# A change to a kernel

A Trainium2 kernel in raw Bass. Each change is traced through the code before it is run; then its result is given, and at the end why.

## The inputs

From the reference program:

~~~python
D_MODEL = 1024
BATCH = 1
SEQ = 256
DEPTH = 2
PLE_DIM = 256
ROPE_THETA = 500000.0
NORM_EPS = 1e-6
Q_BLOCK = 128
DA_HEADS = 4
DA_DQK = 64
DA_DV = 2 * DA_DQK
DA_ROT = DA_DQK // 4
SSD_HEADS = 8
SSD_HEADDIM = 64
SSD_DINNER = SSD_HEADS * SSD_HEADDIM
SSD_GROUPS = 2
SSD_DSTATE = 128
SSD_CONV = 4
SSD_CHUNK = 128
SSD_CONV_DIM = SSD_DINNER + 2 * SSD_GROUPS * SSD_DSTATE
GLA_HEADS = 4
GLA_DK = 64
GLA_DV = 128
GLA_GATE_RANK = 16
GLA_GATE_NORMALIZER = 16.0
GLA_CHUNK = 64
DA_WIDTH = DA_HEADS * DA_DV
GLA_WIDTH = GLA_HEADS * GLA_DV
MIX_WIDTH = DA_WIDTH + SSD_DINNER + GLA_WIDTH
D_FF = -(-8 * D_MODEL // (3 * 256)) * 256
IN_SIZES = (
    DA_HEADS * 2 * DA_DQK,
    DA_HEADS * 2 * DA_DQK,
    DA_WIDTH,
    SSD_DINNER,
    SSD_CONV_DIM,
    SSD_HEADS,
    GLA_HEADS * GLA_DK,
    GLA_HEADS * GLA_DK,
    GLA_WIDTH,
    GLA_WIDTH,
    GLA_GATE_RANK,
)
IN_COLS = sum(IN_SIZES)
IN_SPLITS = tuple(int(v) for v in np.cumsum(IN_SIZES)[:-1])
DEPTH_2 = 1
def setup_inputs(seed=0):
    out = dict(first_inputs(seed))
    for name, value in second_inputs(seed + 1).items():
        if name != "x":
            out[name + "_2"] = value
    return out
def setup_inputs(seed=0):
    import zlib
    import numpy as np
    out = dict(_drawn_inputs(seed))
    spreads = {}
    factors = {'da_q_norm': 3.383,
     'da_k_norm': 4.221,
     'da_lambda_q1': 2.843,
     'da_sub_norm': 3.709,
     'ssd_norm': 2.718,
     'gla_b_gate': 5.251,
     'gla_norm': 3.696,
     'norm1_g_2': 3.499,
     'hg_lower_bounds_2': 3.283,
     'hg_norm_g_2': 5.91,
     'conv_b_2': 3.985,
     'lru_b_r_2': 8.0,
     'lru_b_i_2': 7.051,
     'norm2_g_2': 3.295,
     'b_group_2': 4.441,
     'b_router_2': 5.323,
     'final_g_2': 2.818}
    for name, (base, spread) in spreads.items():
        noise = np.random.default_rng([zlib.crc32(name.encode()), seed]).standard_normal(out[name].shape)
        drawn = base * np.exp(spread * noise) if base else spread * noise
        out[name] = __import__('jax').numpy.asarray(drawn.astype(out[name].dtype))
    for name, factor in factors.items():
        out[name] = (out[name] * factor).astype(out[name].dtype)
    return out
~~~

## The kernel

This version passes the check below. Parts that the changes do not touch are left out, as marked.

~~~python
import math
from contextlib import ExitStack
import concourse.bass as bass
from concourse import mybir
import numpy as np
F32 = mybir.dt.float32
I32 = mybir.dt.int32
ACT = mybir.ActivationFunctionType
ALU = mybir.AluOpType
AX = mybir.AxisListType
P = 128
D = 1024
KD = D // P
SEQ = 256
NT = SEQ // P
DEPTH = 2
EPS = 1e-6
SLOT = 4096
NB = 3
NPS = 8
DA_H, DQK, DV, ROT = 4, 64, 128, 16
ROPE_THETA = 500000.0
SSD_H, SSD_P, SSD_N, SSD_G, CONV = 8, 64, 128, 2, 4
GLA_H, GLA_DK, GLA_DV, GLA_C, GLA_RANK = 4, 64, 128, 64, 16
D_FF = 2816
KF = D_FF // P
MIX = 1536
KM = MIX // P
COL = dict(q=0, k=512, v=1024, z=1536, xbc=2048, dt=3072, gq=3080, gk=3336, gv=3592, gg=4104, lr=4616)
NM = 16
NTOK = NM + SEQ
HG_H = 4
LB = 8
NG, EPG = 4, 8
NE = NG * EPG
DE = 512
KE = DE // P
SL = 64
PAIRS = NE // 2
MAX_PASSES = SEQ // SL
LEVELS = [64, 32, 16, 8, 4, 2, 1]
LAYER_TILES = [
    ("n1", 4), ("q", 2), ("k", 2), ("lr", 1), ("dt", 1), ("xbc", 4), ("qkT", 4), ("v", 2), ("sc", 8), ("gqk", 2), ("xbT", 3),
    ("z", 2), ("at", 3), ("pv", 2), ("cumc", 1), ("cumb", 4), ("cb", 1), ("gv", 2), ("gk", 1), ("gg", 2), ("yd", 2), ("st", 1),
    ("yo", 1), ("keT", 1), ("gst", 3), ("gat", 2), ("go", 2),
    ("mixT", 6), ("wo", 4), ("n2", 4), ("ffn", KF), ("dn", 4), ("n3", 4), ("pT", 1), ("pg", 4), ("pp", 4),
]
N_LEVELS = len(LEVELS) + 1
UNITS = 12
UNITS_AFTER = [[0, 1], [2, 3], [4, 5], [6, 7], [8], [9], [10], [11]]
SECOND_TILES = (
    [("m1", 4), ("mm", 1), ("hf", 4), ("hq", 2), ("hi", 3), ("hog", 2), ("lx", 8), ("hkm", 1), ("hk0", 1), ("hsm", 1), ("hs0", 1)]
    + [tile for i in range(N_LEVELS) for tile in [(("lev", i), 2)] + [(("unit", u), 1) for u in UNITS_AFTER[i]]]
    + [("ho", 2), ("oaT", 2), ("lr_r", 8), ("lr_i", 8), ("ua", 4), ("ub", 4), ("wo2", 4), ("m2", 4), ("rt", 1), ("rk", 1)]
)
def number_tiles():
    first, n = {}, 0
    for name, count in [("cp", 2)]:
        first[name] = n
        n += count
    for layer in range(DEPTH):
        for name, count in LAYER_TILES:
            first[name, layer] = n
            n += count
    for name, count in SECOND_TILES:
        first[name] = n
        n += count
    return first, n
TILE, N_TILES = number_tiles()
ROWS1 = 58
# ... lines 71 to 77 left out
def lambda_init(layer):
    return 0.8 - 0.6 * math.exp(-0.3 * layer)
def first_loads(d, layer):
    w = d["w_in"][layer].rearrange("(k p) n -> p k n", p=P)
    T = lambda name: TILE[name, layer]
    out = []
    def cols(c0, n, tile):
        out.append(([(0, KD, n, w[:, :, c0:c0 + n])], ("full", tile)))
    cols(COL["q"], 512, T("q") + 1)
    cols(COL["k"], 512, T("k") + 1)
    out.append(([(0, KD, 16, w[:, :, COL["lr"]:COL["lr"] + 16]), (KD * 16, KD, 8, w[:, :, COL["dt"]:COL["dt"] + 8])],
                ("full", T("dt"))))
    cols(COL["xbc"], 512, T("xbc") + 1)
    cols(COL["xbc"] + 512, 512, T("xbc") + 3)
# ... lines 92 to 99 left out
    for f in range(KF // 2):
        out.append(([(0, KD, 256, g[:, :, 256 * f:256 * f + 256]), (2048, KD, 256, u[:, :, 256 * f:256 * f + 256])],
                    ("full", T("ffn") + 2 * f + 1)))
    rows(out, d["w_ffn_down"][layer], KF, T("dn") + 3)
    rows(out, d["ple_w_gate"][layer], KD, T("pg") + 3)
    rows(out, d["ple_w_proj"][layer], 2, T("pp") + 3)
    return out
def rows(out, w, k_chunks, last_tile):
    v = w.rearrange("(k p) n -> p k n", p=P)
    for k in range(0, k_chunks, 4):
        n = min(4, k_chunks - k)
        out.append(([(0, n, D, v[:, k:k + n, :])], ("full", last_tile) if k + n == k_chunks else ("used",)))
def second_loads(d):
    w = d["w_in_2"][0].rearrange("(k p) n -> p k n", p=P)
    out = []
    for c0, tile in ((512, TILE["hf"] + 3), (0, TILE["hq"] + 1), (1024, TILE["hi"] + 2), (1536, TILE["hog"] + 1),
                     (2048, TILE["lx"] + 3), (2560, TILE["lx"] + 7), *[(3072 + 512 * i, TILE["unit", 2 * i + 1]) for i in range(UNITS // 2)]):
        out.append(([(0, KD, 512, w[:, :, c0:c0 + 512])], ("full", tile)))
    r = [(0, LB, P, d["lru_w_r_2"][0].rearrange("n i j -> i n j")), (1024, LB, P, d["lru_w_i_2"][0].rearrange("n i j -> i n j"))]
    out.append((r, ("full", TILE["lr_i"] + 7)))
    rows(out, d["w_up_a_2"][0], 4, TILE["ua"] + 3)
    v = d["w_up_b_2"][0].rearrange("(k p) n -> p k n", p=P)
    out.append(([(0, 4, D, v[:, 0:4, :])], ("full", TILE["ub"] + 3)))
    out.append(([(0, 4, D, v[:, 4:8, :])], ("full", TILE["ub"] + 3)))
    rows(out, d["w_out_2"][0], KD, TILE["wo2"] + 3)
    return out
def program(nc, d, out):
    LOADS = first_loads(d, 0) + first_loads(d, 1) + second_loads(d)
    n, freed = 0, []
    for _, by in LOADS:
        if by[0] == "used":
            n += 1
            freed.append(("used", n))
        else:
            freed.append(by)
    N_LOADS = len(LOADS)
    full_at, filled = [], [0] * NB
    for c, (parts, _) in enumerate(LOADS):
        filled[c % NB] += 16 * len(parts)
        full_at.append(filled[c % NB])
    with ExitStack() as ctx:
        def sb(name, shape, dt=F32):
            return ctx.enter_context(nc.sbuf_tensor(name, shape, dt))
        sems = {}
        def sem(name):
            if name not in sems:
                sems[name] = ctx.enter_context(nc.semaphore(name))
            return sems[name]
        ring = sb("weights", [P, NB, SLOT])
        h = sb("h", [P, NT, D])
        hmeta = sb("h_meta", [P, D])
        xT = sb("xT", [P, KM, NTOK])
        xn = sb("xn", [P, NT, D])
        mix = sb("mix", [P, NT, MIX])
# ... lines 154 to 164 left out
        neg = sb("neg", [P, P])
        lev = sb("lev", [P, 8, P])
        xi = sb("xi", [P, P], I32)
        xs_ = sb("xs_", [P, P], I32)
# ... lines 169 to 183 left out
        arena = sb("arena", [P, 22400])
        psum = [ctx.enter_context(nc.psum_tensor(f"bank{i}", [P, 512], F32)) for i in range(NPS)]
        class Carve:
            def __init__(self, at):
                self.at = at
            def take(self, *shape):
                n = int(np.prod(shape))
                v = arena[:, self.at:self.at + n]
                self.at += n
                assert self.at <= 22400, self.at
                if len(shape) == 2:
                    v = v.rearrange("p (a b) -> p a b", a=shape[0])
                elif len(shape) == 3:
                    v = v.rearrange("p (a b c) -> p a b c", a=shape[0], b=shape[1])
                elif len(shape) == 4:
                    v = v.rearrange("p (a b c e) -> p a b c e", a=shape[0], b=shape[1], c=shape[2])
                return v
# ... lines 201 to 236 left out
        lx = c.take(KD, NTOK + CONV - 1)
# ... lines 238 to 241 left out
        R = c.at
# ... lines 243 to 246 left out
        G = c.take(HG_H, SEQ)
        ke0 = c.take(HG_H, P)
        acc = c.take(NT, HG_H, P)
        S = c.take(2, HG_H, P)
# ... lines 251 to 257 left out
        wlev = mflat[:, 0:1024].rearrange("p (a b) -> p a b", a=HG_H)
        qlev = mflat[:, 1024:2048].rearrange("p (a b) -> p a b", a=HG_H)
        klev = mflat[:, 2048:3072].rearrange("p (a b) -> p a b", a=HG_H)
        oaT = mflat[:, 0:1024].rearrange("p (a b) -> p a b", a=4)
# ... lines 262 to 277 left out
        def bc1v(layer, name):
            o, n = BC1[name]
            return bc[:, layer * NBC1 + o:layer * NBC1 + o + n]
        def bc2v(name):
            o, n = BC2[name]
            return bc[:, o:o + n]
        def slot(ch, k, n, off=0):
            return ring[:, ch % NB, off:off + k * n].rearrange("p (k n) -> p k n", k=k)
        class Counts:
            def __init__(self):
                self.seen = {}
            def next(self, name, by=1):
                self.seen[name] = self.seen.get(name, 0) + by
                return self.seen[name]
        def psum_full(tile):
            return sem(f"psum_full{tile % NPS}")
        def psum_free(tile):
            return sem(f"psum_free{tile % NPS}")
        def fills(tile):
            return tile // NPS + 1
        def chunk_full(ch):
            return sem(f"chunk_full{ch % NB}")
        block = ctx.enter_context(nc.Block())
        def pair_full(b):
            return sem(f"pair_full{b}")
        def pair_free(b):
            return sem(f"pair_free{b}")
        @block.sync
        def _(sp):
            sp.dma_start(h[:, :, :], d["x"][0].rearrange("(t p) n -> p t n", p=P)).then_inc(sem("x_loaded"), 16)
            for ch, (parts, _) in enumerate(LOADS):
# ... lines 309 to 314 left out
                for off, k, nn, src in parts:
                    sp.dma_start(slot(ch, k, nn, off), src).then_inc(sem(f"chunk_full{ch % NB}"), 16)
            wg = d["w_gate_2"][0].rearrange("e (k p) n -> e p k n", p=P)
            wu = d["w_up_2"][0].rearrange("e (k p) n -> e p k n", p=P)
            wd = d["w_down_2"][0].rearrange("e (k p) n -> e p k n", p=P)
            wsrc = [(wg, 0, KD), (wu, 0, KD), (wg, 1, KD), (wu, 1, KD), (wd, 0, KE), (wd, 1, KE)]
            def expert_load(pair, c6):
                src, odd, k = wsrc[c6]
                if isinstance(pair, int):
                    v = src[2 * pair + odd]
                else:
                    v = src[bass.ds(pair * 2 + odd, 1)].rearrange("e p k n -> (e p) k n")
                sp.dma_start(expert_slot[c6].rearrange("p (k n) -> p k n", k=k), v).then_inc(sem(f"expert_chunk{c6}"), 16)
            def pair_loads(n, pair):
                sp.wait_ge(pair_full(3), n)
                expert_load(pair, 0)
                expert_load(pair, 1)
                sp.wait_ge(pair_full(0), n * 2)
                expert_load(pair, 2)
                expert_load(pair, 3)
                sp.wait_ge(sem("down0_used"), n)
                expert_load(pair, 4)
                sp.wait_ge(pair_full(2), n * 2)
                expert_load(pair, 5)
# ... lines 339 to 360 left out
        def _(g):
# ... lines 362 to 385 left out
            def rsqrt(cols):
                g.wait_ge(sem("power_asked"), n.next("power_asked"))
                g.tensor_tensor(st2[:, 0:cols], st1[:, 0:cols], mhalf[:, 0:cols], ALU.pow).then_inc(sem("power_done"), 1)
# ... lines 389 to 408 left out
            g.dma_start(bc2v("brt"), d["b_router_2"][0].rearrange("g e -> (g e)").partition_broadcast(P)).then_inc(sem("late_rows_loaded"), 16)
            g.memset(lx[:, :, 0:CONV - 1], 0.0).then_inc(sem("zeros"), 1)
            rsqrt(3)
            for i in range(len(LEVELS)):
                g.wait_ge(sem("w_ready"), n.next("w_ready"))
                if i:
                    g.wait_ge(psum_full(TILE["lev", i - 1] + 1), fills(TILE["lev", i - 1] + 1))
                else:
                    g.wait_ge(sem("h_norm"), n.next("h_norm"))
                g.tensor_tensor(klev, kT[:, :, NM:NTOK], wlev, ALU.mult).then_inc(sem("klev_ready"), 1)
            rsqrt(8)
            rsqrt(2)
# ... lines 421 to 424 left out
        def _(pe):
            n = Counts()
            mm = nc.tensor.matmul
            def claim(tile):
                if tile >= NPS:
                    pe.wait_ge(psum_free(tile - NPS), fills(tile - NPS))
                return psum[tile % NPS]
            def tokens_out(tile, ch, t0=NM):
                pe.wait_ge(chunk_full(ch), full_at[ch])
                w = slot(ch, KD, 512)
                for t in range(NT):
                    b = claim(tile + t)
                    for k in range(KD):
                        ins = mm(b[:, :], xT[:, k, t0 + P * t:t0 + P * t + P], w[:, k, :], start=(k == 0), stop=(k == KD - 1))
                    ins.then_inc(psum_full(tile + t), 1)
            def channels_out(tile, ch, n0, nt, per):
                pe.wait_ge(chunk_full(ch), full_at[ch])
                w = slot(ch, KD, 512)
                for m in range(4):
                    b = claim(tile + m // per)
                    o = (m % per) * nt
                    for k in range(KD):
                        ins = mm(b[:, o:o + nt], w[:, k, P * m:P * m + P], xT[:, k, n0:n0 + nt], start=(k == 0), stop=(k == KD - 1))
                    if m % per == per - 1:
                        ins.then_inc(psum_full(tile + m // per), 1)
            def transposes(tile, src, cols, q=P):
                b = claim(tile)
                for j, at in enumerate(cols):
                    ins = nc.tensor.transpose(b[:, q * j:q * j + q], src[0:q, at:at + P], ident[0:q, 0:q])
                ins.then_inc(psum_full(tile), 1)
            def norm_turns(tile, src):
                for t in range(NT):
                    for half in range(2):
                        transposes(tile + 2 * t + half, src[:, t, :], [512 * half + P * j for j in range(4)])
            def rows_out(tile, ch, k_chunks, lhs, mark):
                banks = [claim(tile + i) for i in range(4)]
                for k in range(k_chunks):
                    if k % 4 == 0:
                        pe.wait_ge(chunk_full(ch), full_at[ch])
                    kn = min(4, k_chunks - (k - k % 4))
                    w = slot(ch, kn, D)
# ... lines 466 to 482 left out
            for layer in range(DEPTH):
                T = lambda name: TILE[name, layer]
# ... lines 485 to 489 left out
                tokens_out(T("k"), ch + 1)
                pe.wait_ge(chunk_full(ch + 2), full_at[ch + 2])
                b = claim(T("lr"))
                w = slot(ch + 2, KD, 16)
# ... lines 494 to 640 left out
                for f in range(KF):
                    if f % 2 == 0:
                        pe.wait_ge(chunk_full(ch + f // 2), full_at[ch + f // 2])
                    b = claim(T("ffn") + f)
                    for q in range(2):
# ... lines 646 to 673 left out
            for i in range(5):
                pe.wait_ge(psum_free(TILE["m1"] + i), fills(TILE["m1"] + i))
            channels_out(TILE["hf"], ch, 0, NTOK, 1)
            channels_out(TILE["hq"], ch + 1, NM, SEQ, 2)
            tokens_out(TILE["hi"], ch + 2)
            b = claim(TILE["hi"] + 2)
            w = slot(ch + 2, KD, 512)
            for k in range(KD):
                ins = mm(b[0:NM, :], xT[:, k, 0:NM], w[:, k, :], start=(k == 0), stop=(k == KD - 1))
            ins.then_inc(psum_full(TILE["hi"] + 2), 1)
            tokens_out(TILE["hog"], ch + 3)
            channels_out(TILE["lx"], ch + 4, 0, NTOK, 1)
            channels_out(TILE["lx"] + 4, ch + 5, 0, NTOK, 1)
            pe.wait_ge(sem("ke_ready"), n.next("ke_ready"))
            b = claim(TILE["hkm"])
# ... lines 689 to 694 left out
            ins.then_inc(psum_full(TILE["hk0"]), 1)
            pe.wait_ge(psum_free(TILE["hkm"]), fills(TILE["hkm"]))
            pe.wait_ge(psum_free(TILE["hk0"]), fills(TILE["hk0"]))
            b = claim(TILE["hsm"])
            kem = wlev[0:NM, :, 0:P]
            for hh in range(HG_H):
                ins = mm(b[:, P * hh:P * hh + P], kem[:, hh, :], vt[0:NM, 2, P * hh:P * hh + P], start=True, stop=True)
            ins.then_inc(psum_full(TILE["hsm"]), 1)
            b = claim(TILE["hs0"])
            for hh in range(HG_H):
                ins = mm(b[:, P * hh:P * hh + P], ke0[:, hh, :], vt[:, 0, P * hh:P * hh + P], start=True, stop=True)
            ins.then_inc(psum_full(TILE["hs0"]), 1)
            for i in range(N_LEVELS):
                if i < len(LEVELS):
                    pe.wait_ge(sem("klev_ready"), n.next("klev_ready"))
                    pe.wait_ge(sem("qlev_ready"), n.next("qlev_ready"))
                    ka, qa = klev, qlev
                else:
                    ka, qa = kT[:, :, NM:NTOK], qT
                for t in range(NT):
                    tile = TILE["lev", i] + t
                    b = claim(tile)
                    for hh in range(HG_H):
                        ins = mm(b[:, P * hh:P * hh + P], ka[:, hh, P * t:P * t + P], qa[:, hh, P * t:P * t + P], start=True, stop=True)
                    ins.then_inc(psum_full(tile), 1)
                for u in UNITS_AFTER[i]:
                    uc = ch + 6 + u // 2
                    pe.wait_ge(chunk_full(uc), full_at[uc])
                    b = claim(TILE["unit", u])
                    for m in range(2):
                        for k in range(KD):
                            ins = mm(b[:, 256 * m:256 * m + 256], slot(uc, KD, 512)[:, k, P * (2 * (u % 2) + m):P * (2 * (u % 2) + m) + P],
                                     xT[:, k, NM:NTOK], start=(k == 0), stop=(k == KD - 1))
                    ins.then_inc(psum_full(TILE["unit", u]), 1)
            ch += 12
            pe.wait_ge(sem("inter_ready"), n.next("inter_ready"))
            for t in range(NT):
                b = claim(TILE["ho"] + t)
                for hh in range(HG_H):
                    mm(b[:, P * hh:P * hh + P], qlev[:, hh, P * t:P * t + P], S[:, t, hh, :], start=True, stop=False)
                    ins = mm(b[:, P * hh:P * hh + P], acc[:, t, hh, :], vt[:, t, P * hh:P * hh + P], start=False, stop=True)
                ins.then_inc(psum_full(TILE["ho"] + t), 1)
            pe.wait_ge(sem("oa_ready"), n.next("oa_ready"))
            for t in range(NT):
                transposes(TILE["oaT"] + t, oa[:, t, :], [P * j for j in range(4)])
            pe.wait_ge(sem("xc_ready"), n.next("xc_ready"))
            pe.wait_ge(chunk_full(ch), full_at[ch])
            for i, name in enumerate(("lr_r", "lr_i")):
                w = slot(ch, LB, P, 1024 * i)
                for m in range(LB):
                    b = claim(TILE[name] + m)
                    mm(b[:, 0:NTOK], w[:, m, :], xc[:, m, :], start=True, stop=True).then_inc(psum_full(TILE[name] + m), 1)
            ch += 1
            for i in range(2):
                pe.wait_ge(psum_free(TILE["oaT"] + i), fills(TILE["oaT"] + i))
            pe.wait_ge(chunk_full(ch), full_at[ch])
            for m in range(KD):
                b = claim(TILE["ua"] + m // 2)
                o = 256 * (m % 2)
                for k in range(4):
                    ins = mm(b[:, o:o + 256], slot(ch, 4, D)[:, k, P * m:P * m + P], oaT[:, k, :], start=(k == 0), stop=(k == 3))
                if m % 2:
                    ins.then_inc(psum_full(TILE["ua"] + m // 2), 1)
            pe.wait_ge(sem("lru_ready"), n.next("lru_ready"))
            pe.wait_ge(chunk_full(ch + 1), full_at[ch + 1])
            pe.wait_ge(chunk_full(ch + 2), full_at[ch + 2])
            for m in range(KD):
                b = claim(TILE["ub"] + m // 2)
                o = 256 * (m % 2)
                for k in range(KD):
                    ins = mm(b[:, o:o + 256], slot(ch + 1 + k // 4, 4, D)[:, k % 4, P * m:P * m + P], th[:, k, NM:NTOK], start=(k == 0), stop=(k == KD - 1))
                if m % 2:
                    ins.then_inc(psum_full(TILE["ub"] + m // 2), 1)
            ch += 3
            pe.wait_ge(sem("merged_ready"), n.next("merged_ready"))
            ch = rows_out(TILE["wo2"], ch, KD, lambda k, t: mTt[:, k, P * t:P * t + P], True)
            pe.wait_ge(sem("xn_ready"), n.next("xn_ready"))
            norm_turns(TILE["m2"], xn)
            for i in range(4):
                pe.wait_ge(psum_free(TILE["m2"] + i), fills(TILE["m2"] + i))
            pe.wait_ge(sem("route_weights_loaded"), 16 * 6)
            pe.wait_ge(sem("late_rows_loaded"), 16 * 5)
            b = claim(TILE["rt"])
            for t in range(NT):
                for k in range(KD):
                    ins = mm(b[:, 64 * t:64 * t + NG + NE], xT[:, k, NM + P * t:NM + P * t + P], wrt[:, k, :], start=(k == 0), stop=(k == KD - 1))
            ins.then_inc(psum_full(TILE["rt"]), 1)
            assert ch == N_LOADS, (ch, N_LOADS)
            pe.wait_ge(sem("chosen_ready"), n.next("chosen_ready"))
            b = claim(TILE["rk"])
            mm(b[:, 0:NE], tri[:, :], chosen[:, 0, :], start=True, stop=True)
            mm(b[:, NE:2 * NE], tri[:, :], chosen[:, 1, :], start=True, stop=False)
            mm(b[:, NE:2 * NE], ones[:, :], chosen[:, 0, :], start=False, stop=True)
            mm(b[:, 2 * NE:3 * NE], ones[:, :], chosen[:, 0, :], start=True, stop=False)
            mm(b[:, 2 * NE:3 * NE], ones[:, :], chosen[:, 1, :], start=False, stop=True).then_inc(psum_full(TILE["rk"]), 1)
            for i in range(NPS):
                pe.wait_ge(psum_free(N_TILES - NPS + i), fills(N_TILES - NPS + i))
            def sum_up(start=False):
                for q in range(4):
                    t, half = divmod(q, 2)
                    ins = mm(psum[4 + q][:, :], pickT[:, P * t:P * t + P], yE[:, 512 * half:512 * half + 512],
                             start=start, stop=True, skip_group_check=True)
                return ins
            def pair(n):
                pe.wait_ge(sem("pick_ready"), n + 1)
# ... lines 800 to 852 left out
        def _(act):
            n = Counts()
            def copy(dst, tile, src, func=ACT.Copy, **kw):
                act.wait_ge(psum_full(tile), fills(tile))
                act.activation(dst, src, func, **kw).then_inc(psum_free(tile), 1)
# ... lines 858 to 887 left out
            for layer in range(DEPTH):
                T = lambda name: TILE[name, layer]
                def tokens(name, col, func=ACT.Copy):
                    for t in range(NT):
                        copy(tm[:, t, col:col + 512], T(name) + t, psum[(T(name) + t) % NPS][:, :], func)
# ... lines 893 to 909 left out
                act.wait_ge(sem("act_step"), n.next("act_step"))
                act.activation(s8[:, 6:8, 0:8], s8[:, 6:8, 0:8], ACT.Exp, scale=-1.0).then_inc(sem("act_step"), 1)
                act.wait_ge(sem("act_step"), n.next("act_step"))
                act.activation(s8[:, 6:8, 0:8], s8[:, 6:8, 0:8], ACT.Ln, bias=1.0).then_inc(sem("softplus_ln"), 1)
                act.activation(s8[:, 8, 0:8], bc1v(layer, "alog"), ACT.Exp).then_inc(sem("softplus_ln"), 1)
                act.wait_ge(sem("lam_dots"), n.next("lam_dots"))
                act.activation(s8[:, 4, 0:2], s8[:, 5, 0:2], ACT.Exp).then_inc(sem("lam_exp"), 1)
                tokens("v", 1024)
                for t in range(NT):
                    act.wait_ge(sem("scores_ready"), n.next("scores_ready"))
                    act.activation(sc[t], sc[t], ACT.Exp).then_inc(sem("exp_done"), 1)
                for i in range(2):
                    b = psum[(T("gqk") + i) % NPS]
                    copy(gqk[:, 2 * i:2 * i + 2, :], T("gqk") + i, b[:, :].rearrange("p (m t) -> p m t", m=2))
                tokens("z", 1536, ACT.Silu)
                act.wait_ge(sem("cum_ready"), n.next("cum_ready"))
                act.activation(s8[:, 13:15, 0:16], s8[:, 11:13, 0:16], ACT.Exp).then_inc(sem("cum_exp"), 1)
                for t in range(NT):
                    act.wait_ge(sem("seg_ready"), n.next("seg_ready"))
                    act.activation(decay[:, t], decay[:, t], ACT.Exp).then_inc(sem("decay_exp"), 1)
                tokens("gv", 2048)
                act.wait_ge(sem("gate_ready"), n.next("gate_ready"))
                act.activation(gtmp, gcum, ACT.Abs).then_inc(sem("act_step"), 1)
                act.wait_ge(sem("act_step"), n.next("act_step"))
                act.activation(gtmp, gtmp, ACT.Exp, scale=-1.0).then_inc(sem("act_step"), 1)
                act.wait_ge(sem("act_step"), n.next("act_step"))
                act.activation(gtmp, gtmp, ACT.Ln, bias=1.0).then_inc(sem("gate_ln"), 1)
# ... lines 937 to 940 left out
                act.activation(enb, gcum, ACT.Exp, scale=-1.0)
                act.activation(ke, gtmp, ACT.Exp).then_inc(sem("gla_exp"), 1)
                for t in range(NT):
                    for q in range(3):
# ... lines 945 to 953 left out
                for t in range(NT):
                    for half in range(2):
                        tile = T("n3") + 2 * t + half
                        copy(xT[:, 4 * half:4 * half + 4, NM + P * t:NM + P * t + P], tile,
                             psum[tile % NPS][:, :].rearrange("p (j t) -> p j t", j=4))
                copy(pT.rearrange("p a b -> p (a b)"), T("pT"), psum[T("pT") % NPS][:, :])
# ... lines 960 to 963 left out
            for m in range(4):
                copy(fT[:, m, :], TILE["hf"] + m, psum[(TILE["hf"] + m) % NPS][:, 0:NTOK])
            act.wait_ge(psum_free(TILE["hf"] + 3), fills(TILE["hf"] + 3))
            act.activation(kT, fT, ACT.Sigmoid, scale=-1.0).then_inc(sem("act_step"), 1)
# ... lines 968 to 980 left out
            act.wait_ge(sem("gend_ready"), n.next("gend_ready"))
            act.activation(fT[:, :, 0:NM], fT[:, :, 0:NM], ACT.Exp)
            act.activation(klev[:, :, 0:P], klev[:, :, 0:P], ACT.Exp).then_inc(sem("gend_exp"), 1)
            for m in range(KD):
                copy(lx[:, m, CONV - 1:], TILE["lx"] + m, psum[(TILE["lx"] + m) % NPS][:, 0:NTOK])
            copy(wlev[0:NM, :, 0:P], TILE["hkm"], psum[TILE["hkm"] % NPS][0:NM, :].rearrange("p (h d) -> p h d", h=4))
            copy(ke0, TILE["hk0"], psum[TILE["hk0"] % NPS][:, :].rearrange("p (h d) -> p h d", h=4))
            def copy_unit(u):
                dst, func = ((ly, ACT.Copy), (ga, ACT.Sigmoid), (gb, ACT.Sigmoid))[u // 4]
                copy(dst[:, 2 * (u % 4):2 * (u % 4) + 2, :], TILE["unit", u],
                     psum[TILE["unit", u] % NPS][:, :].rearrange("p (m t) -> p m t", m=2), func)
            for i in range(N_LEVELS):
                if i < len(LEVELS):
                    act.wait_ge(sem("diff_ready"), n.next("diff_ready"))
                    act.activation(wlev, wlev, ACT.Abs).then_inc(sem("act_step"), 1)
                    act.wait_ge(sem("act_step"), n.next("act_step"))
                    act.activation(wlev, wlev, ACT.Exp, scale=-1.0).then_inc(sem("w_ready"), 1)
                for u in UNITS_AFTER[i - 1] if i else ():
                    copy_unit(u)
            for u in UNITS_AFTER[-1]:
                copy_unit(u)
            act.wait_ge(sem("qexp_asked"), n.next("qexp_asked"))
            act.activation(wlev, G, ACT.Exp).then_inc(sem("qexp_done"), 1)
            act.wait_ge(sem("xc_ready"), n.next("xc_ready"))
            for name, dst, o in (("lr_r", ra, CP2["br"]), ("lr_i", iu, CP2["bi"])):
                for m in range(LB):
                    copy(dst[:, m, :], TILE[name] + m, psum[(TILE[name] + m) % NPS][:, 0:NTOK], ACT.Sigmoid, bias=cp2[:, o + m:o + m + 1])
            act.wait_ge(sem("lam_ready"), n.next("lam_ready"))
            act.activation(s8[:, 20, 0:8], cp2[:, 72:80], ACT.Abs).then_inc(sem("act_step"), 1)
            act.wait_ge(sem("act_step"), n.next("act_step"))
            act.activation(s8[:, 20, 0:8], s8[:, 20, 0:8], ACT.Exp, scale=-1.0).then_inc(sem("act_step"), 1)
            act.wait_ge(sem("act_step"), n.next("act_step"))
            act.activation(s8[:, 20, 0:8], s8[:, 20, 0:8], ACT.Ln, bias=1.0).then_inc(sem("lam_ln"), 1)
            act.wait_ge(sem("loga_ready"), n.next("loga_ready"))
            act.activation(th, ra, ACT.Tanh, scale=-1.0).then_inc(sem("act_step"), 1)
            act.wait_ge(sem("act_step"), n.next("act_step"))
            act.activation(ra, ra, ACT.Exp).then_inc(sem("a_ready"), 1)
            act.wait_ge(sem("gelu_asked"), n.next("gelu_asked"))
            act.activation(iu[:, :, NM:], iu[:, :, NM:], ACT.Tanh, scale=math.sqrt(2 / math.pi)).then_inc(sem("gelu_tanh"), 1)
            act.wait_ge(sem("sq_ready"), n.next("sq_ready"))
            act.activation(th, th, ACT.Sqrt).then_inc(sem("sq_done"), 1)
            act.wait_ge(sem("route_exp_asked"), n.next("route_exp_asked"))
            act.activation(s8[:, 2:4, 0:NG], s8[:, 2:4, 0:NG], ACT.Exp)
            act.activation(s8[:, 4, 0:2], s8[:, 4, 0:2], ACT.Exp).then_inc(sem("route_exp"), 1)
            act.wait_ge(sem("passes_ready"), 1)
            n_passes = act.value_load(passes[0:1, 0:1], min_val=1, max_val=MAX_PASSES)
            with act.Fori(0, n_passes) as turn:
                with act.Fori(0, PAIRS) as i:
                    n_ = turn * PAIRS + i
                    act.wait_ge(pair_full(1), n_ * 2 + 1)
                    act.activation(xsE[:, 4:8, :], psum[1][:, :].rearrange("p (k n) -> p k n", k=4), ACT.Copy).then_inc(pair_free(1), 1)
                    act.wait_ge(pair_full(3), n_ + 1)
                    act.activation(silE[:, 0, :], psum[3][:, 0:KE * SL], ACT.Silu).then_inc(sem("expert_silu"), 1)
                    act.wait_ge(pair_full(0), n_ * 2 + 2)
# ... lines 1035 to 1040 left out
        def _(v):
            n = Counts()
            TT, TS, STT = nc.vector.tensor_tensor, nc.vector.tensor_scalar, nc.vector.scalar_tensor_tensor
            def bank(tile):
                return psum[tile % NPS]
            def rsqrt(cols, width):
                TS(st1[:, 0:cols], st1[:, 0:cols], 1.0 / width, EPS, ALU.mult, ALU.add).then_inc(sem("power_asked"), 1)
                v.wait_ge(sem("power_done"), n.next("power_done"))
# ... lines 1049 to 1074 left out
            def norm_evac(tile, gain):
                for t in range(NT):
                    for half in range(2):
                        k = tile + 2 * t + half
                        v.wait_ge(psum_full(k), fills(k))
                        src = bank(k)[:, :].rearrange("p (j t) -> p j t", j=4)
                        dst = xT[:, 4 * half:4 * half + 4, NM + P * t:NM + P * t + P]
                        if gain is None:
                            nc.vector.tensor_copy(dst, src).then_inc(psum_free(k), 1)
                        else:
                            TT(dst, src, gain[:, 4 * half:4 * half + 4].unsqueeze(2).to_broadcast([P, 4, P]), ALU.mult).then_inc(psum_free(k), 1)
            def add_rows(tile):
                for i in range(4):
                    k = tile + i
                    dst = h[:, i // 2, 512 * (i % 2):512 * (i % 2) + 512]
                    v.wait_ge(psum_full(k), fills(k))
                    TT(dst, dst, bank(k)[:, :], ALU.add).then_inc(psum_free(k), 1)
                    v.wait_ge(psum_free(k), fills(k))
# ... lines 1093 to 1095 left out
            for layer in range(DEPTH):
                T = lambda name: TILE[name, layer]
# ... lines 1098 to 1100 left out
                if layer == 0:
# ... lines 1102 to 1109 left out
                    for i, b in enumerate(LEVELS):
                        TS(lev[:, i, :], xf[:, :], float(b), None, ALU.is_ge).then_inc(sem("dve_step"), 1)
                        v.wait_ge(sem("dve_step"), n.next("dve_step"))
                        STT(lev[:, i, :], xf[:, :], float(2 * b), lev[:, i, :], ALU.is_lt, ALU.mult).then_inc(sem("dve_step"), 1)
                        v.wait_ge(sem("dve_step"), n.next("dve_step"))
                    nc.vector.tensor_copy(lev[:, 7, :], ident[:, :]).then_inc(sem("dve_step"), 1)
                    v.wait_ge(sem("dve_step"), n.next("dve_step"))
                    v.wait_ge(sem("bc_loaded"), 16 * 27)
# ... lines 1118 to 1462 left out
            v.wait_ge(sem("dve_step"), n.next("dve_step"))
            TT(fT, fT, s8[:, 17, 0:4].unsqueeze(2).to_broadcast([P, 4, NTOK]), ALU.add).then_inc(sem("f_ready"), 1)
            v.wait_ge(sem("f_ready"), n.next("f_ready"))
            v.wait_ge(sem("f_ln"), n.next("f_ln"))
# ... lines 1467 to 1493 left out
            def level_diff(i):
                b2 = 2 * LEVELS[i]
                gv = g2.rearrange("p (n b) -> p n b", b=b2)
                TT(w2.rearrange("p (n b) -> p n b", b=b2), gv,
                          gv[:, :, b2 // 2 - 1:b2 // 2].to_broadcast([P, 1024 // b2, b2]), ALU.subtract).then_inc(sem("diff_ready"), 1)
                v.wait_ge(sem("diff_ready"), n.next("diff_ready"))
            level_diff(0)
            for i in range(len(LEVELS) + 1):
                if i < len(LEVELS):
                    v.wait_ge(sem("w_ready"), i + 1)
                    TT(qlev, qT, wlev, ALU.mult).then_inc(sem("qlev_ready"), 1)
                    v.wait_ge(sem("qlev_ready"), n.next("qlev_ready"))
                    v.wait_ge(sem("klev_ready"), i + 1)
# ... lines 1507 to 1522 left out
            v.sem_inc(sem("qexp_asked"), 1)
            v.wait_ge(sem("qexp_done"), n.next("qexp_done"))
            for hh in range(HG_H):
                STT(S[:, 1, hh, :], S[:, 0, hh, :], wlev[:, hh, P - 1:P], S[:, 1, hh, :], ALU.mult, ALU.add).then_inc(sem("dve_step"), 1)
                v.wait_ge(sem("dve_step"), n.next("dve_step"))
            TT(qlev, qT, wlev, ALU.mult).then_inc(sem("inter_ready"), 1)
            v.wait_ge(sem("inter_ready"), n.next("inter_ready"))
            for t in range(NT):
                k = TILE["ho"] + t
                v.wait_ge(psum_full(k), fills(k))
                nc.vector.tensor_copy(oa[:, t, :], bank(k)[:, :]).then_inc(psum_free(k), 1)
# ... lines 1534 to 1550 left out
            for t in range(NT):
                k = TILE["oaT"] + t
                v.wait_ge(psum_full(k), fills(k))
                nc.vector.tensor_copy(oaT[:, :, P * t:P * t + P], bank(k)[:, :].rearrange("p (j t) -> p j t", j=4)).then_inc(psum_free(k), 1)
            v.wait_ge(sem("zeros"), n.next("zeros"))
            for m in range(KD):
                TS(xc[:, m, :], lx[:, m, 0:NTOK], cp2[:, 16 + m:17 + m], cp2[:, 48 + m:49 + m], ALU.mult, ALU.add).then_inc(sem("dve_step"), 1)
                v.wait_ge(sem("dve_step"), n.next("dve_step"))
                for j in range(1, CONV):
                    STT(xc[:, m, :], lx[:, m, j:j + NTOK], cp2[:, 16 + 8 * j + m:17 + 8 * j + m], xc[:, m, :], ALU.mult, ALU.add).then_inc(sem("dve_step"), 1)
                    v.wait_ge(sem("dve_step"), n.next("dve_step"))
            v.sem_inc(sem("xc_ready"), 1)
# ... lines 1563 to 1565 left out
            lam8 = s8[:, 21, 0:8]
            TS(lam8, cp2[:, 72:80], -1.0, 0.0, ALU.mult, ALU.max).then_inc(sem("dve_step"), 1)
            v.wait_ge(sem("dve_step"), n.next("dve_step"))
            TT(lam8, lam8, s8[:, 20, 0:8], ALU.add).then_inc(sem("dve_step"), 1)
            v.wait_ge(sem("dve_step"), n.next("dve_step"))
            TS(lam8, lam8, -8.0, None, ALU.mult).then_inc(sem("dve_step"), 1)
            v.wait_ge(sem("dve_step"), n.next("dve_step"))
            TT(ra, ra, lam8.unsqueeze(2).to_broadcast([P, 8, NTOK]), ALU.mult).then_inc(sem("loga_ready"), 1)
            v.wait_ge(sem("loga_ready"), n.next("loga_ready"))
            TT(xc, xc, iu, ALU.mult).then_inc(sem("dve_step"), 1)
            v.wait_ge(sem("dve_step"), n.next("dve_step"))
            v.wait_ge(sem("a_ready"), n.next("a_ready"))
            iux = iu[:, :, NM:]
            TT(iux, ly, ly, ALU.mult).then_inc(sem("dve_step"), 1)
            v.wait_ge(sem("dve_step"), n.next("dve_step"))
            TS(iux, iux, 0.044715, 1.0, ALU.mult, ALU.add).then_inc(sem("dve_step"), 1)
            v.wait_ge(sem("dve_step"), n.next("dve_step"))
            TT(iux, iux, ly, ALU.mult).then_inc(sem("gelu_asked"), 1)
            v.wait_ge(sem("gelu_asked"), n.next("gelu_asked"))
            v.wait_ge(sem("gelu_tanh"), n.next("gelu_tanh"))
            STT(ly, iux, 1.0, ly, ALU.add, ALU.mult).then_inc(sem("dve_step"), 1)
            v.wait_ge(sem("dve_step"), n.next("dve_step"))
            TT(iu, ra, ra, ALU.mult).then_inc(sem("dve_step"), 1)
            v.wait_ge(sem("dve_step"), n.next("dve_step"))
            STT(th, iu, 1.0, th, ALU.add, ALU.mult).then_inc(sem("sq_ready"), 1)
            v.wait_ge(sem("sq_ready"), n.next("sq_ready"))
            v.wait_ge(sem("sq_done"), n.next("sq_done"))
            TT(xc, xc, th, ALU.mult).then_inc(sem("dve_step"), 1)
            v.wait_ge(sem("dve_step"), n.next("dve_step"))
            for m in range(KD):
                nc.vector.tensor_tensor_scan(th[:, m, :], ra[:, m, :], xc[:, m, :], 0.0, ALU.mult, ALU.add).then_inc(sem("dve_step"), 1)
                v.wait_ge(sem("dve_step"), n.next("dve_step"))
            STT(th[:, :, NM:], th[:, :, NM:], 0.5, ly, ALU.mult, ALU.mult).then_inc(sem("lru_ready"), 1)
            v.wait_ge(sem("lru_ready"), n.next("lru_ready"))
            for i in range(4):
                k = TILE["ua"] + i
                v.wait_ge(psum_full(k), fills(k))
                TT(ga[:, 2 * i:2 * i + 2, :], ga[:, 2 * i:2 * i + 2, :], bank(k)[:, :].rearrange("p (m t) -> p m t", m=2), ALU.mult).then_inc(psum_free(k), 1)
                v.wait_ge(psum_free(k), fills(k))
            for i in range(4):
                k = TILE["ub"] + i
                v.wait_ge(psum_full(k), fills(k))
                TT(gb[:, 2 * i:2 * i + 2, :], gb[:, 2 * i:2 * i + 2, :], bank(k)[:, :].rearrange("p (m t) -> p m t", m=2), ALU.mult).then_inc(psum_free(k), 1)
                v.wait_ge(psum_free(k), fills(k))
            TT(mTt, ga, gb, ALU.add).then_inc(sem("merged_ready"), 1)
            v.wait_ge(sem("merged_ready"), n.next("merged_ready"))
            add_rows(TILE["wo2"])
            norm_rows(gain_row=bc2v("n2"))
            norm_evac(TILE["m2"], None)
            k = TILE["rt"]
            v.wait_ge(psum_full(k), fills(k))
            lg = mflat[:, 0:72].rearrange("p (t e) -> p t e", t=2)
            bias = bc[:, 2560:2596].unsqueeze(1).to_broadcast([P, NT, NG + NE])
            TT(lg, bank(k)[:, 0:P].rearrange("p (t e) -> p t e", t=2)[:, :, 0:NG + NE], bias, ALU.add).then_inc(psum_free(k), 1)
            v.wait_ge(psum_free(k), fills(k))
# ... lines 1621 to 1626 left out
            def first_max(val, w, mx, hot, at):
                b3 = [P, NT, w]
                nc.vector.reduce_max(mx, val, axis=AX.X).then_inc(sem("dve_step"), 1)
                v.wait_ge(sem("dve_step"), n.next("dve_step"))
                TT(hot, val, mx.unsqueeze(2).to_broadcast(b3), ALU.is_equal).then_inc(sem("dve_step"), 1)
                v.wait_ge(sem("dve_step"), n.next("dve_step"))
                TT(hot, hot, iof[:, 0:w].unsqueeze(1).to_broadcast(b3), ALU.mult).then_inc(sem("dve_step"), 1)
                v.wait_ge(sem("dve_step"), n.next("dve_step"))
                nc.vector.tensor_reduce(at, hot, AX.X, ALU.min).then_inc(sem("dve_step"), 1)
                v.wait_ge(sem("dve_step"), n.next("dve_step"))
                TT(hot, iof[:, 0:w].unsqueeze(1).to_broadcast(b3), at.unsqueeze(2).to_broadcast(b3), ALU.is_equal).then_inc(sem("dve_step"), 1)
                v.wait_ge(sem("dve_step"), n.next("dve_step"))
# ... lines 1639 to 1652 left out
            m1, a1, h1 = s8[:, 5, 4:6], s8[:, 5, 6:8], s8[:, 13:15, 0:8]
            m2, a2, h2 = s8[:, 5, 8:10], s8[:, 5, 10:12], s8[:, 16:18, 0:8]
            first_max(sel, EPG, m1, h1, a1)
            STT(sel, h1, -3e38, sel, ALU.mult, ALU.add).then_inc(sem("dve_step"), 1)
            v.wait_ge(sem("dve_step"), n.next("dve_step"))
            first_max(sel, EPG, m2, h2, a2)
            TT(s8[:, 4, 0:2], m2, m1, ALU.subtract).then_inc(sem("route_exp_asked"), 1)
            v.wait_ge(sem("route_exp_asked"), n.next("route_exp_asked"))
            hs = s8[:, 19:21, 0:8]
# ... lines 1662 to 1734 left out
_INS = ['x', 'p', 'positions', 'attn_norm', 'w_in', 'da_q_norm', 'da_k_norm', 'da_lambda_q1', 'da_lambda_k1',
# ... lines 1736 to 1741 left out
def kernel(**inputs):
# ... lines 1743 to 1748 left out
    for name in _INS:
        a = _np.ascontiguousarray(inputs[name])
        arrays[f"in_{name}"] = a
        d[name] = nc.dram_tensor(f"in_{name}", a.shape, _mybir.dt.from_np(a.dtype), kind="ExternalInput").ap()
    out = nc.dram_tensor("out_0", (1, SEQ, D), _mybir.dt.float32, kind="ExternalOutput").ap()
# ... lines 1754 to 1757 left out
~~~

## The check

Each version is built for the chip and then run in the instruction-level simulator with its race detector on. The run must end, and the outputs must be finite and agree with the reference within bounds. A version can fail by a data race, a semaphore race, a deadlock, NaN or inf, wrong values, a read of memory that it has not written, or a refusal by the build. The simulator fills memory that was never written with NaN and refuses most reads of bytes that still belong to an earlier tile.

## Change 1, to the kernel above

~~~diff
--- before.py
+++ after.py
@@ -47,11 +47,15 @@
 ]
 N_LEVELS = len(LEVELS) + 1
 UNITS = 12
-UNITS_AFTER = [[0, 1], [2, 3], [4, 5], [6, 7], [8], [9], [10], [11]]
+UNITS_AFTER = [[0], [], [1], [], [2], [], [3], [4]]
+UNITS_NORM, UNITS_CONV, UNITS_LRU = [5, 6], [7, 8, 9], [10, 11]
+def unit_tiles(units):
+    return [(("unit", u), 1) for u in units]
 SECOND_TILES = (
     [("m1", 4), ("mm", 1), ("hf", 4), ("hq", 2), ("hi", 3), ("hog", 2), ("lx", 8), ("hkm", 1), ("hk0", 1), ("hsm", 1), ("hs0", 1)]
-    + [tile for i in range(N_LEVELS) for tile in [(("lev", i), 2)] + [(("unit", u), 1) for u in UNITS_AFTER[i]]]
-    + [("ho", 2), ("oaT", 2), ("lr_r", 8), ("lr_i", 8), ("ua", 4), ("ub", 4), ("wo2", 4), ("m2", 4), ("rt", 1), ("rk", 1)]
+    + [tile for i in range(N_LEVELS) for tile in [(("lev", i), 2)] + unit_tiles(UNITS_AFTER[i])]
+    + [("ho", 2)] + unit_tiles(UNITS_NORM) + [("oaT", 2)] + unit_tiles(UNITS_CONV) + [("lr_r", 8), ("lr_i", 8), ("ua", 4)]
+    + unit_tiles(UNITS_LRU) + [("ub", 4), ("wo2", 4), ("m2", 4), ("rt", 1), ("rk", 1)]
 )
 def number_tiles():
     first, n = {}, 0
@@ -113,11 +117,12 @@
     w = d["w_in_2"][0].rearrange("(k p) n -> p k n", p=P)
     out = []
     for c0, tile in ((512, TILE["hf"] + 3), (0, TILE["hq"] + 1), (1024, TILE["hi"] + 2), (1536, TILE["hog"] + 1),
-                     (2048, TILE["lx"] + 3), (2560, TILE["lx"] + 7), *[(3072 + 512 * i, TILE["unit", 2 * i + 1]) for i in range(UNITS // 2)]):
+                     (2048, TILE["lx"] + 3), (2560, TILE["lx"] + 7), *[(3072 + 512 * i, TILE["unit", 2 * i + 1]) for i in range(UNITS // 2 - 1)]):
         out.append(([(0, KD, 512, w[:, :, c0:c0 + 512])], ("full", tile)))
     r = [(0, LB, P, d["lru_w_r_2"][0].rearrange("n i j -> i n j")), (1024, LB, P, d["lru_w_i_2"][0].rearrange("n i j -> i n j"))]
     out.append((r, ("full", TILE["lr_i"] + 7)))
     rows(out, d["w_up_a_2"][0], 4, TILE["ua"] + 3)
+    out.append(([(0, KD, 512, w[:, :, 5632:6144])], ("full", TILE["unit", UNITS - 1])))
     v = d["w_up_b_2"][0].rearrange("(k p) n -> p k n", p=P)
     out.append(([(0, 4, D, v[:, 0:4, :])], ("full", TILE["ub"] + 3)))
     out.append(([(0, 4, D, v[:, 4:8, :])], ("full", TILE["ub"] + 3)))
@@ -704,6 +709,19 @@
             for hh in range(HG_H):
                 ins = mm(b[:, P * hh:P * hh + P], ke0[:, hh, :], vt[:, 0, P * hh:P * hh + P], start=True, stop=True)
             ins.then_inc(psum_full(TILE["hs0"]), 1)
+            unit_chunk = {u: ch + 6 + u // 2 for u in range(UNITS - 2)}
+            unit_chunk.update({u: ch + 6 + UNITS // 2 - 1 + 2 for u in UNITS_LRU})
+            ch += 6 + UNITS // 2 - 1
+            def units_out(units):
+                for u in units:
+                    uc = unit_chunk[u]
+                    pe.wait_ge(chunk_full(uc), full_at[uc])
+                    b = claim(TILE["unit", u])
+                    for m in range(2):
+                        for k in range(KD):
+                            ins = mm(b[:, 256 * m:256 * m + 256], slot(uc, KD, 512)[:, k, P * (2 * (u % 2) + m):P * (2 * (u % 2) + m) + P],
+                                     xT[:, k, NM:NTOK], start=(k == 0), stop=(k == KD - 1))
+                    ins.then_inc(psum_full(TILE["unit", u]), 1)
             for i in range(N_LEVELS):
                 if i < len(LEVELS):
                     pe.wait_ge(sem("klev_ready"), n.next("klev_ready"))
@@ -717,16 +735,7 @@
                     for hh in range(HG_H):
                         ins = mm(b[:, P * hh:P * hh + P], ka[:, hh, P * t:P * t + P], qa[:, hh, P * t:P * t + P], start=True, stop=True)
                     ins.then_inc(psum_full(tile), 1)
-                for u in UNITS_AFTER[i]:
-                    uc = ch + 6 + u // 2
-                    pe.wait_ge(chunk_full(uc), full_at[uc])
-                    b = claim(TILE["unit", u])
-                    for m in range(2):
-                        for k in range(KD):
-                            ins = mm(b[:, 256 * m:256 * m + 256], slot(uc, KD, 512)[:, k, P * (2 * (u % 2) + m):P * (2 * (u % 2) + m) + P],
-                                     xT[:, k, NM:NTOK], start=(k == 0), stop=(k == KD - 1))
-                    ins.then_inc(psum_full(TILE["unit", u]), 1)
-            ch += 12
+                units_out(UNITS_AFTER[i])
             pe.wait_ge(sem("inter_ready"), n.next("inter_ready"))
             for t in range(NT):
                 b = claim(TILE["ho"] + t)
@@ -734,9 +743,11 @@
                     mm(b[:, P * hh:P * hh + P], qlev[:, hh, P * t:P * t + P], S[:, t, hh, :], start=True, stop=False)
                     ins = mm(b[:, P * hh:P * hh + P], acc[:, t, hh, :], vt[:, t, P * hh:P * hh + P], start=False, stop=True)
                 ins.then_inc(psum_full(TILE["ho"] + t), 1)
+            units_out(UNITS_NORM)
             pe.wait_ge(sem("oa_ready"), n.next("oa_ready"))
             for t in range(NT):
                 transposes(TILE["oaT"] + t, oa[:, t, :], [P * j for j in range(4)])
+            units_out(UNITS_CONV)
             pe.wait_ge(sem("xc_ready"), n.next("xc_ready"))
             pe.wait_ge(chunk_full(ch), full_at[ch])
             for i, name in enumerate(("lr_r", "lr_i")):
@@ -755,6 +766,8 @@
                     ins = mm(b[:, o:o + 256], slot(ch, 4, D)[:, k, P * m:P * m + P], oaT[:, k, :], start=(k == 0), stop=(k == 3))
                 if m % 2:
                     ins.then_inc(psum_full(TILE["ua"] + m // 2), 1)
+            ch += 1
+            units_out(UNITS_LRU)
             pe.wait_ge(sem("lru_ready"), n.next("lru_ready"))
             pe.wait_ge(chunk_full(ch + 1), full_at[ch + 1])
             pe.wait_ge(chunk_full(ch + 2), full_at[ch + 2])
@@ -997,10 +1010,11 @@
                     act.activation(wlev, wlev, ACT.Exp, scale=-1.0).then_inc(sem("w_ready"), 1)
                 for u in UNITS_AFTER[i - 1] if i else ():
                     copy_unit(u)
-            for u in UNITS_AFTER[-1]:
+            for u in UNITS_AFTER[-1] + UNITS_NORM + UNITS_CONV:
+                if u == UNITS_NORM[0]:
+                    act.wait_ge(sem("qexp_asked"), n.next("qexp_asked"))
+                    act.activation(wlev, G, ACT.Exp).then_inc(sem("qexp_done"), 1)
                 copy_unit(u)
-            act.wait_ge(sem("qexp_asked"), n.next("qexp_asked"))
-            act.activation(wlev, G, ACT.Exp).then_inc(sem("qexp_done"), 1)
             act.wait_ge(sem("xc_ready"), n.next("xc_ready"))
             for name, dst, o in (("lr_r", ra, CP2["br"]), ("lr_i", iu, CP2["bi"])):
                 for m in range(LB):
@@ -1019,6 +1033,8 @@
             act.activation(iu[:, :, NM:], iu[:, :, NM:], ACT.Tanh, scale=math.sqrt(2 / math.pi)).then_inc(sem("gelu_tanh"), 1)
             act.wait_ge(sem("sq_ready"), n.next("sq_ready"))
             act.activation(th, th, ACT.Sqrt).then_inc(sem("sq_done"), 1)
+            for u in UNITS_LRU:
+                copy_unit(u)
             act.wait_ge(sem("route_exp_asked"), n.next("route_exp_asked"))
             act.activation(s8[:, 2:4, 0:NG], s8[:, 2:4, 0:NG], ACT.Exp)
             act.activation(s8[:, 4, 0:2], s8[:, 4, 0:2], ACT.Exp).then_inc(sem("route_exp"), 1)
@@ -1575,6 +1591,8 @@
             TT(xc, xc, iu, ALU.mult).then_inc(sem("dve_step"), 1)
             v.wait_ge(sem("dve_step"), n.next("dve_step"))
             v.wait_ge(sem("a_ready"), n.next("a_ready"))
+            for u in range(4):
+                v.wait_ge(psum_free(TILE["unit", u]), fills(TILE["unit", u]))
             iux = iu[:, :, NM:]
             TT(iux, ly, ly, ALU.mult).then_inc(sem("dve_step"), 1)
             v.wait_ge(sem("dve_step"), n.next("dve_step"))
@@ -1600,11 +1618,15 @@
             for i in range(4):
                 k = TILE["ua"] + i
                 v.wait_ge(psum_full(k), fills(k))
+                u = TILE["unit", 4 + i]
+                v.wait_ge(psum_free(u), fills(u))
                 TT(ga[:, 2 * i:2 * i + 2, :], ga[:, 2 * i:2 * i + 2, :], bank(k)[:, :].rearrange("p (m t) -> p m t", m=2), ALU.mult).then_inc(psum_free(k), 1)
                 v.wait_ge(psum_free(k), fills(k))
             for i in range(4):
                 k = TILE["ub"] + i
                 v.wait_ge(psum_full(k), fills(k))
+                u = TILE["unit", 8 + i]
+                v.wait_ge(psum_free(u), fills(u))
                 TT(gb[:, 2 * i:2 * i + 2, :], gb[:, 2 * i:2 * i + 2, :], bank(k)[:, :].rearrange("p (m t) -> p m t", m=2), ALU.mult).then_inc(psum_free(k), 1)
                 v.wait_ge(psum_free(k), fills(k))
             TT(mTt, ga, gb, ALU.add).then_inc(sem("merged_ready"), 1)
~~~

### Trace

1. Hunks in order.
 - Tables: `UNITS_AFTER` becomes `[[0], [], [1], [], [2], [], [3], [4]]`. Units 5-6 follow `ho`, 7-9 follow `oaT`, and 10-11 follow `ua`. This renumbers tiles, hence PSUM banks and `fills`.
 - `second_loads`: the chunk for units 10-11 moves behind `w_up_a_2`.
 - PE: `unit_chunk`, `units_out`, new `ch` arithmetic, and three new call sites. The unit loop inside the levels goes.
 - ACT: the `qexp` exchange now precedes unit 5's copy. Units 10-11 are copied after `sq_done`.
 - DVE: waits on `psum_free` of units 0-3, 4-7 and 8-11 before `ly`, `ga` and `gb` are read.

2. Tile numbers, relative to the first level tile as 0:
 - L0 0,1; u0 2; L1 3,4; L2 5,6; u1 7; L3 8,9; L4 10,11; u2 12; L5 13,14; L6 15,16; u3 17; L7 18,19; u4 20.
 - ho 21,22; u5 23; u6 24; oaT 25,26; u7-u9 27-29; lr_r 30-37; lr_i 38-45; ua 46-49; u10 50; u11 51; ub 52-55; wo2 56-59; m2 60-63; rt 64; rk 65.
 Every unit occurs once, so the total stays 66 and `N_TILES` is unchanged. The PE program visits tiles in exactly this order, so each bank's fill count matches `tile // NPS + 1`.

3. Chunks, with c the value of `ch` at `hf`. The load list is c..c+5 for hf to lx, c+6..c+10 for units 0-9, c+11 for lr, c+12 for ua, c+13 for units 10-11, c+14 and c+15 for ub, and c+16 and c+17 for wo2.
 On PE, `u: ch + 6 + u // 2` gives c+6..c+10, and `ch + 6 + UNITS // 2 - 1 + 2` gives c+13. `ch += 6 + UNITS // 2 - 1` gives c+11 for lr, the next `ch += 1` gives c+12 for ua, and the added one gives c+13. `slot(ch + 1 + k // 4, ...)` is then c+14 and c+15, and `ch += 3` gives c+16. The closing assert holds, since the number of loads is unchanged. The column start 5632 equals 3072 + 512*5, and `u % 2` still picks units 10 and 11 out of it.

4. Can a ring slot be refilled while a unit still reads it? SP's reuse wait (lines 309 to 314) is left out; the list it is given is printed. Chunk c+13 names `TILE["unit", 11]`, the last reader, and c+10 names unit 9. Each other unit chunk names its odd unit, which PE issues second. The Trainium skill's TensorE page states that matmuls start and complete in program order, so the odd unit's increment covers the even one. With three slots, c+13 follows c+10 (u9), c+14 follows c+11 (lr_i's last), c+15 follows c+12 (ua's last), and c+16 follows c+13 (u11). PE reaches each of those before it needs the dependent chunk, so there is no cycle through SP.

5. Does a bank claim block PE for ever during the levels? `claim` waits for the free of tile-8.
 - First trips: L2's second tile (6) needs hsm (-2), and u1 (7) needs hs0 (-1). The DVE lines that empty these are left out. Formerly tiles 6 and 7 were u2 and u3, issued straight after L1 and before L2, so their release could not depend on L2. They are now needed no earlier than after L1.
 - L3 (8,9) needs L0. L4 (10,11) needs u0 and L1's first tile. ACT copies u0 at i=1, after level 1's `w_ready`.
 - Middle: u2 (12) needs L1's second tile. L6 (15,16) needs u1, copied by ACT at i=3, and L3's first tile.
 - Last: u3 (17) needs L3's second tile, L7 (18,19) needs L4, and u4 (20) needs u2, copied at i=5.
 Formerly a level needed the level two back. The need is now older, so the level loop is less tight than before.

6. Does the moved `qexp` exchange form a cycle? ACT leaves the loop having copied u3 at i=7, then copies u4, which PE issues after L7 with no wait on `inter_ready`. At u5 it waits `qexp_asked`, writes `wlev`, and increments `qexp_done`. DVE then writes `qlev` and increments `inter_ready`; PE issues ho (needing L5), then u5 and u6 (needing L6). Only then does ACT need u5. Had ACT copied u5 first, `inter_ready` could not have come; the `if u == UNITS_NORM[0]` test runs once, ahead of that copy. DVE's `sem_inc(sem("qexp_asked"))` does not need any unit from u4 on.

7. Does ACT then stall with PE on oaT and the convolution? oaT (25,26) needs u3 and L7's first tile. PE waits `oa_ready`; part of DVE's work there is left out, but ACT's printed stream had no service between `qexp_done` and `xc_ready` before the change either. Units 7-9 (27-29) need L7's second tile, u4 and u5; the first is DVE's, the others ACT frees in order. ACT copies units 6-9 without needing DVE beyond `oa_ready`. DVE's convolution waits on no unit, so `xc_ready` comes. lr_r (30-37) needs ho's second tile, u5, u6, both oaT tiles and u7-u9, all freed by then.

8. Tail. ua needs lr_i 38-41, u10 and u11 need lr_i 42 and 43: all ACT copies that precede its `lam_ready` wait. PE issues u10 and u11 before waiting `lru_ready`, so ACT finds them full after `sq_done`. Could DVE's new waits block `sq_ready`? The wait ahead of the gelu covers units 0-3 only, freed long before. ub (52-55) needs lr_i 44,45 and ua 0,1; DVE frees ua after `lru_ready`, waiting on units 4-7, already copied. The ub loop waits on 8-11; the last two come from ACT, which at that point waits for nothing from DVE. wo2 (56-59) needs ua 2,3 and u10, u11. No cycle.

9. Data order. `ly` is written by u0-u3 and first read at `TT(iux, ly, ly, ...)`, behind the four new waits. `ga` pair i is unit 4+i and `gb` pair i is unit 8+i, per `u // 4` and `u % 4`; each product waits on exactly its unit. Those increments sit on the ACTIVATE itself, which the Trainium skill's PSUM page gives as a completion signal. Could a later fill's increment satisfy such a wait early? The next increment on that bank requires the next claim, which waits on this very release, so fills are ordered.

10. Moved reads of `xT`: units 5-11 now read `xT[:, k, NM:NTOK]` as late as after ua. The next printed writer is `norm_evac(TILE["m2"], None)`. It follows `mTt`, which follows `psum_free` of u11, itself after u11's matmuls. Carves of `oa`, `mTt` and `xc` are left out; `xT` has its own `sb` allocation. Can the later writes to `ly`, `ga`, `gb` damage an overlaid buffer? Formerly their contents already had to survive from the levels to the same final reads, so nothing else may use those bytes in between. `wlev` shares bytes with `oaT`, but its last write still precedes `inter_ready` and oaT.

11. Operand legality: the moved matmuls and activations keep their shapes and their two 256-column groups per bank, run one after the other. The second group's start clears bits, not the finished first half's data, by the Trainium skill's PSUM page.

12. Weighing: no fault was met. The riskiest access is the late read of `gb` for units 10-11, closed by `v.wait_ge(psum_free(u), fills(u))`; next is the `qexp` exchange, closed by its place before u5's copy. What remains is a hidden alias or wait in unprinted lines. The forecast is a pass.

Verdict before the run: it passes the check (chance of passing: 90 in 100).

### Result

The version passed the check.

## Why change 1 passed

A near version failed with a data race:

~~~text
RaceCondition: Single-core race (core 0)
READ(arena) without proper synchronization with prior op WRITE(arena) which is Activation instruction #280, but this READ is only synchronized with Activation instructions through #279.
Prior Instruction I-4425 : ACT Activation wait:S[psum_full0]>=40 out=[dt.float32@arena_set+7320:[[22400, 128], [1, 512]]] in=[dt.float32@bank0_set:[[512, 128], [1, 512]], 0, 1, 0] func=ActivationFunctionType.Sigmoid  update:S[psum_free0]++1
[cut]
~~~

From that version to this one:

~~~diff
--- before.py
+++ after.py
@@ -1592,4 +1592,6 @@
             v.wait_ge(sem("dve_step"), n.next("dve_step"))
             v.wait_ge(sem("a_ready"), n.next("a_ready"))
+            for u in range(4):
+                v.wait_ge(psum_free(TILE["unit", u]), fills(TILE["unit", u]))
             iux = iu[:, :, NM:]
             TT(iux, ly, ly, ALU.mult).then_inc(sem("dve_step"), 1)
@@ -1617,4 +1619,6 @@
                 k = TILE["ua"] + i
                 v.wait_ge(psum_full(k), fills(k))
+                u = TILE["unit", 4 + i]
+                v.wait_ge(psum_free(u), fills(u))
                 TT(ga[:, 2 * i:2 * i + 2, :], ga[:, 2 * i:2 * i + 2, :], bank(k)[:, :].rearrange("p (m t) -> p m t", m=2), ALU.mult).then_inc(psum_free(k), 1)
                 v.wait_ge(psum_free(k), fills(k))
@@ -1622,4 +1626,6 @@
                 k = TILE["ub"] + i
                 v.wait_ge(psum_full(k), fills(k))
+                u = TILE["unit", 8 + i]
+                v.wait_ge(psum_free(u), fills(u))
                 TT(gb[:, 2 * i:2 * i + 2, :], gb[:, 2 * i:2 * i + 2, :], bank(k)[:, :].rearrange("p (m t) -> p m t", m=2), ALU.mult).then_inc(psum_free(k), 1)
                 v.wait_ge(psum_free(k), fills(k))
~~~

The place most easily broken is the late filling of `gb`. ACT now copies units 10 and 11 after `act.activation(th, th, ACT.Sqrt).then_inc(sem("sq_done"), 1)`, the last ACT signal DVE takes before `TT(gb...)` in the near version.

The message names a Sigmoid from bank 0 waiting for fill 40, which is tile 312. The first level tile is 262, and unit 10 is the fiftieth after it: 312. Its writer is therefore unit 10's copy. The reader line is cut; likely it is the `TT(gb...)` for i=2. Synchronization through #279 but not #280 fits a DVE that had waited `sq_done` only.

`ub`'s fullness does not help: its claims need lr_i and ua tiles, never unit 10's release. In the starting kernel every unit copy preceded `xc_ready` on ACT, so later ACT signals that DVE awaited covered `gb`.

The passing version has `u = TILE["unit", 8 + i]` and `v.wait_ge(psum_free(u), fills(u))`, which meets that ACTIVATE's own increment. Unit 11 has the same gap, not run alone. Units 0 to 9 precede `sq_done` on ACT, so that signal likely covers their later `ga` and `gb` products, and `a_ready` covers `ly`. The rule, from the message: a read must be synchronized with the prior write's instruction.

On a chip. No chip run of this version is shown, and a pass in the simulator leaves that open.

The trace in hindsight. The forecast was right. Steps 8 and 9 decided it: units 10-11 are copied after `sq_done`, and each `gb` product waits on its own unit.

Step 5, "Formerly a level needed the level two back", is false for the last two: the old level 6 needed units 6 and 7, and the old level 7 needed level 4's second tile and unit 8. Step 7, "Units 7-9 (27-29) need L7's second tile, u4 and u5", is false: 29 - 8 = 21, ho's first tile, which DVE frees.

Steps 4, 5, 6, 7 and 10 leaned on left-out lines: SP's reuse wait, the releases of hsm and hs0, DVE's work before `qexp_asked` and `oa_ready`, and the carves. The pass settles these doubts for the simulator.

To carry over. When copies move behind the last signal a consumer took from their engine, check that the consumer waits on each moved copy's own increment, on that of a later compute or drain instruction of that engine, or on a signal that another engine sends after such a wait. Here that meant units 10 and 11 before the `gb` products.
